# A change to a kernel

A Trainium2 kernel in Tile. Each change is traced through the code before it is run; then its result is given, and at the end why.

## The inputs

From the reference program:

~~~python
D_MODEL = 1024
BATCH = 1
SEQ = 512
DEPTH = 2
HEAD_DIM = 64
N_SLOTS = D_MODEL // HEAD_DIM
SB_HEADS = N_SLOTS // 2
SB_WIDTH = SB_HEADS * HEAD_DIM
DIFF_HEADS = N_SLOTS // 4
DIFF_VDIM = 2 * HEAD_DIM
DIFF_WIDTH = DIFF_HEADS * DIFF_VDIM
DIFF_QK_WIDTH = DIFF_HEADS * 2 * HEAD_DIM
EVEN_IN = 3 * SB_WIDTH + 2 * DIFF_QK_WIDTH + DIFF_WIDTH
DIL_HEADS = N_SLOTS
ODD_IN = 3 * DIL_HEADS * HEAD_DIM
DIL_BRANCHES = ((128, 1), (512, 4), (2048, 16))
W_MAX = 2048
Q_BLOCK = 128
NUM_BUCKETS = 32
MAX_DISTANCE = 128
D_FF = 4 * D_MODEL
PLE_DIM = 256
N_EVEN = (DEPTH + 1) // 2
N_ODD = DEPTH // 2
NORM_EPS = 1e-6
SUBLN_EPS = 1e-5
NEG = -1e30
kernel_name = "hybrid_stickbreak_diff_dilated_trunk"
_drawn_inputs = setup_inputs
def setup_inputs(seed: int = 0) -> dict:
    key = jax.random.key(seed)
    ks = jax.random.split(key, 24)
    nrm = jax.random.normal
    f32 = jnp.float32
    D = D_MODEL
    return {
        "x": nrm(ks[0], (BATCH, SEQ, D), f32),
        "p": nrm(ks[1], (DEPTH, BATCH, SEQ, PLE_DIM), f32),
        "t5_table": 0.5 * nrm(ks[2], (NUM_BUCKETS, N_SLOTS), f32),
        "w_in_even": nrm(ks[3], (N_EVEN, D, EVEN_IN), f32) * D ** -0.5,
        "w_out_even": nrm(ks[4], (N_EVEN, SB_WIDTH + DIFF_WIDTH, D), f32) * (SB_WIDTH + DIFF_WIDTH) ** -0.5,
        "lambda_q1": 0.1 * nrm(ks[5], (N_EVEN, HEAD_DIM), f32),
        "lambda_k1": 0.1 * nrm(ks[6], (N_EVEN, HEAD_DIM), f32),
        "lambda_q2": 0.1 * nrm(ks[7], (N_EVEN, HEAD_DIM), f32),
        "lambda_k2": 0.1 * nrm(ks[8], (N_EVEN, HEAD_DIM), f32),
        "subln_g": 1.0 + 0.02 * nrm(ks[9], (N_EVEN, DIFF_VDIM), f32),
        "w_in_odd": nrm(ks[10], (N_ODD, D, ODD_IN), f32) * D ** -0.5,
        "w_out_odd": nrm(ks[11], (N_ODD, DIL_HEADS * HEAD_DIM, D), f32) * (DIL_HEADS * HEAD_DIM) ** -0.5,
        "norm_mix_g": 1.0 + 0.02 * nrm(ks[12], (DEPTH, D), f32),
        "norm_mlp_g": 1.0 + 0.02 * nrm(ks[13], (DEPTH, D), f32),
        "w_mlp_up": nrm(ks[14], (DEPTH, D, D_FF), f32) * D ** -0.5,
        "w_mlp_down": nrm(ks[15], (DEPTH, D_FF, D), f32) * D_FF ** -0.5,
        "norm_ple_g": 1.0 + 0.02 * nrm(ks[16], (DEPTH, D), f32),
        "w_ple_gate": nrm(ks[17], (DEPTH, D, D), f32) * D ** -0.5,
        "w_ple_proj": nrm(ks[18], (DEPTH, PLE_DIM, D), f32) * PLE_DIM ** -0.5,
        "final_norm_g": 1.0 + 0.02 * nrm(ks[19], (D,), f32),
    }
def setup_inputs(seed=0):
    import zlib
    import numpy as np
    out = dict(_drawn_inputs(seed))
    spreads = {}
    factors = {'lambda_q1': 8.0,
     'lambda_k2': 2.956,
     'subln_g': 5.209,
     'norm_mix_g': 2.82,
     'norm_mlp_g': 2.744,
     'norm_ple_g': 8.0,
     'final_norm_g': 2.841}
    for name, (base, spread) in spreads.items():
        noise = np.random.default_rng([zlib.crc32(name.encode()), seed]).standard_normal(out[name].shape)
        drawn = base * np.exp(spread * noise) if base else spread * noise
        out[name] = __import__('jax').numpy.asarray(drawn.astype(out[name].dtype))
    for name, factor in factors.items():
        out[name] = (out[name] * factor).astype(out[name].dtype)
    return out
~~~

## The kernel

This version passes the check below. Parts that the changes do not touch are left out, as marked.

~~~python
import math
from contextlib import ExitStack
from itertools import chain
import numpy as np
import concourse.bass as bass
import concourse.tile as tile
from concourse import mybir
from concourse.masks import make_identity
from concourse._compat import with_exitstack
F32 = mybir.dt.float32
F32R = mybir.dt.float32r
I32 = mybir.dt.int32
AF = mybir.ActivationFunctionType
ALU = mybir.AluOpType
AX = mybir.AxisListType
P = 128
D = 1024
S = 512
KT = D // P
QT = S // P
HD = 64
FF = 4 * D
PLE = 256
DEPTH = 2
NORM_EPS = 1e-6
SUBLN_EPS = 1e-5
LAMBDA_INIT = 0.8 - 0.6 * math.exp(-0.3 * 0)
BIG = 1e30
UL = 640
WARM = 10
PVLAG = 2
GROUPS = ((2, 3, 0, 1), (0, 1, 2, 3))
def _bucket(dist):
    n = np.maximum(dist, 0)
    nf = np.maximum(n, 1).astype(np.float32)
    large = 16 + (np.log(nf / np.float32(16)) / np.float32(math.log(8.0)) * np.float32(16)).astype(np.int32)
    return np.where(n < 16, n, np.minimum(large, 31))
def _consts():
    d = np.arange(UL) - P
    onehot = np.zeros((32, UL), np.float32)
    b = _bucket(d)
    onehot[b, np.arange(UL)] = 1.0
    offs = np.zeros((2, UL), np.float32)
    cnt = (
        ((d >= 0) & (d <= 128)).astype(np.int64)
        + ((d >= 0) & (d <= 512) & (d % 4 == 0))
        + ((d >= 0) & (d <= 2048) & (d % 16 == 0))
    )
    offs[0] = np.where(d >= 0, 0.0, BIG)
    offs[1] = np.where(cnt > 0, -np.log(np.maximum(cnt, 1)), BIG)
    return onehot, offs
# ... lines 52 to 57 left out
):
    nc = tc.nc
    uid = [0]
    def nm(s):
        uid[0] += 1
        return f"{s}_{uid[0]}"
    cpool = ctx.enter_context(tc.tile_pool(name="cpool", bufs=1))
    dpool = ctx.enter_context(tc.tile_pool(name="dpool", bufs=1, space=bass.MemoryType.DRAM))
    wpool = ctx.enter_context(tc.tile_pool(name="wpool", bufs=2))
    apool = ctx.enter_context(tc.tile_pool(name="apool", bufs=8))
    spool = ctx.enter_context(tc.tile_pool(name="spool", bufs=8))
    psum = ctx.enter_context(tc.tile_pool(name="psum", bufs=2, space=bass.MemoryType.PSUM))
    def const(shape, name, dtype=F32):
        return cpool.tile(shape, dtype, tag=name, name=name)
    T_BUFS = {"e": 5, "tmp": 1, "tmp2": 3}
    mix = []
    def t2k(tag, pool=None, dtype=F32):
        return (pool or (mix[0] if tag in ("tmp", "tmp2") else spool)).tile([P, S], dtype, tag=tag, name=nm(tag), bufs=T_BUFS.get(tag, 2))
    def col(name="c"):
        return spool.tile([P, 1], F32, tag="col", name=nm(name), bufs=24)
    PS_BUFS = {"mm": 2, "sc": 2, "tp": 2, "pv": 2}
    def ps(tag):
        return psum.tile([P, S], F32, tag=tag, name=nm(tag), bufs=PS_BUFS[tag])
    wide = ["mm", "mm", "sc", "sc", "tp", "tp", "pv", "pv"]
    wide_i = [0]
    def ps_wide():
        t = ps(wide[wide_i[0] % 8])
        wide_i[0] += 1
        return t
    lo_eng = [nc.gpsimd]
    def wload(src):
        raw = wpool.tile([P, src.shape[-1]], F32, tag="raw", name=nm("raw"), bufs=2)
        nc.sync.dma_start(raw, src)
        return raw
    def wsplit(raw, i, nk, n, pool=None):
        bufs = 3 if pool is None else 4
        hi = (pool or wpool).tile([P, nk, n], F32R, tag="wh", name=nm("wh"), bufs=bufs)
        lo = (pool or wpool).tile([P, nk, n], F32R, tag="wl", name=nm("wl"), bufs=bufs)
        src = raw[:, i * nk * n:(i + 1) * nk * n].rearrange("p (k c) -> p k c", k=nk)
        nc.scalar.activation(hi, src, AF.Copy)
        if lo_eng[0] is nc.gpsimd:
            for x in range(2):
                kx = slice(x * nk // 2, (x + 1) * nk // 2)
                nc.gpsimd.tensor_tensor(lo[:, kx], src[:, kx], hi[:, kx].bitcast(F32), op=ALU.subtract)
        else:
            nc.vector.tensor_tensor(lo, src, hi.bitcast(F32), op=ALU.subtract)
        return hi, lo
    def block(src, nk, n):
        raw = wload(src)
        return [wsplit(raw, i, nk, n) for i in range(src.shape[-1] // (nk * n))]
    warm_end = []
    def mm3(acc, lh, ll, rh, rl, start, stop):
        mm = nc.tensor.matmul(acc, lh, rh, start=start, stop=False)
        if warm_end:
            order(mm.ins, warm_end.pop())
        nc.tensor.matmul(acc, lh, rl, start=False, stop=False)
        nc.tensor.matmul(acc, ll, rh, start=False, stop=stop)
    def lin(acc, wh, wl, ahl, k0, nk, start=True, stop=True):
        for k in range(nk):
            ah, al = ahl[k0 + k]
            mm3(acc, wh[:, k], wl[:, k], ah, al, start and k == 0, stop and k == nk - 1)
    def lin_units(accs, ws, ahl, k0, nk, outer):
        pairs = [(i, k) for k in range(nk) for i in range(len(accs))] if outer else \
            [(i, k) for i in range(len(accs)) for k in range(nk)]
        for i, k in pairs:
            ah, al = ahl[k0 + k]
            mm3(accs[i], ws[i][0][:, k], ws[i][1][:, k], ah, al, k == 0, k == nk - 1)
            yield 2.0
    def run(units):
        for _ in units:
            pass
    LEAD = 8.0
    def interleave(units, total, steps):
        spent, at = -LEAD, 0
        for cost in units:
            spent += cost
            while at < len(steps) and at * (total - LEAD) < spent * len(steps):
                steps[at]()
                at += 1
        for step in steps[at:]:
            step()
    last_split = []
    def split_tile(src, scale=None, bufs=8):
        hi = apool.tile([P, S], F32R, tag="hi", name=nm("hi"), bufs=bufs)
        lo = apool.tile([P, S], F32R, tag="lo", name=nm("lo"), bufs=bufs)
        if scale is None:
            nc.scalar.activation(hi, src, AF.Copy)
            nc.vector.tensor_tensor(lo, src, hi.bitcast(F32), op=ALU.subtract)
        else:
            last_split[:] = [nc.scalar.activation(hi, src, AF.Copy, scale=scale).ins]
            nc.vector.scalar_tensor_tensor(lo, src, scale, hi.bitcast(F32), op0=ALU.mult, op1=ALU.subtract)
        return hi, lo
    ident = const([P, P], "ident")
    make_identity(nc, ident)
    ones_d = t2k("e")[:, 0:P]
    nc.vector.memset(ones_d, 1.0 / D)
    ones_r = const([P, P], "ones_r", F32R)
# ... lines 155 to 158 left out
    nc.vector.memset(eps_s, SUBLN_EPS)
    mask = t2k("e")[:, 0:P]
    nc.gpsimd.memset(mask, 0.0)
    nc.gpsimd.affine_select(
# ... lines 163 to 169 left out
    def rsqrt(y, t, mean, eps, eps_t, scale=1.0, tables=None):
        ln = nc.scalar.activation(y, mean, AF.Ln, bias=eps_t, scale=scale)
        if tables is not None:
            order(ln.ins, tables)
        nc.scalar.activation(y, y, AF.Exp, scale=-0.5)
        nc.vector.tensor_tensor(t, y, y, op=ALU.mult)
        nc.vector.scalar_tensor_tensor(t, mean, eps / scale, t, op0=ALU.add, op1=ALU.mult)
        nc.vector.scalar_tensor_tensor(y, t, 3.0 / scale, y, op0=ALU.subtract, op1=ALU.mult)
    def use_tables(after):
        ins = nc.scalar.preload_act_table_set("natural_log_exp_and_others").ins
        for a in after:
            order(ins, a)
        return ins
    def order(later, earlier):
        tc.add_manual_dep(
            later, earlier.name,
            mybir.DependencyInfo(mybir.DependencyClass.NoSync, mybir.DependencyReason.DATA),
            reason="activation tables")
    class Norm:
        def __init__(self, kind, layer):
            self.kind, self.layer, self.hl, self.acc = kind, layer, {}, None
        def done(self, k, stats=True):
            self.hl[k] = split_tile(h[k], gcol(self.kind, self.layer, k))
            if stats:
                self.stats(k)
        def stats(self, k, after=()):
            sq = t2k("e" if self.acc else "rstd")
            act = nc.scalar.activation(sq, h[k], AF.Square)
            for a in after:
                order(act.ins, a)
            if self.acc is None:
                self.acc = sq
            else:
                nc.vector.tensor_tensor(self.acc, self.acc, sq, op=ALU.add)
        def finish(self, tables=None):
            mp = ps("tp")
            hi, lo = t2k("e", dtype=F32R), t2k("e", dtype=F32R)
            nc.scalar.activation(hi, self.acc, AF.Copy)
            nc.vector.tensor_tensor(lo, self.acc, hi.bitcast(F32), op=ALU.subtract)
            nc.tensor.matmul(mp, ones_r, hi, start=True, stop=False)
            nc.tensor.matmul(mp, ones_r, lo, start=False, stop=True)
            rsqrt(self.acc, t2k("e"), mp, NORM_EPS, eps_n, tables=tables)
            return self.acc
        def parts(self):
            return [self.hl[k] for k in range(KT)]
    def newton(y, x, t):
        nc.vector.tensor_tensor(t, y, y, op=ALU.mult)
        nc.vector.scalar_tensor_tensor(t, t, -0.5, x, op0=ALU.mult, op1=ALU.mult)
        nc.vector.scalar_tensor_tensor(y, t, 1.5, y, op0=ALU.add, op1=ALU.mult)
    def rsqrt_cols(dst, x, t):
        nc.vector.tensor_scalar(dst.bitcast(I32), x.bitcast(I32), 1, None, op0=ALU.arith_shift_right)
        nc.vector.tensor_scalar(
            dst.bitcast(I32), dst.bitcast(I32), -1, 0x5F3759DF, op0=ALU.mult, op1=ALU.add)
        for _ in range(3):
            newton(dst, x, t)
    def tok_cols(rstd):
        rp = ps("tp")
        for t in range(QT):
            nc.tensor.transpose(rp[:, t * P:(t + 1) * P], rstd[:, t * P:(t + 1) * P], ident)
        rc = spool.tile([P, QT], F32, tag="rcol", name=nm("rcol"), bufs=2)
        nc.vector.tensor_scalar(rc, rp.rearrange("p (t c) -> p t c", c=P)[:, :, 0], -0.5, None, op0=ALU.mult)
        return rc
# ... lines 232 to 235 left out
    def gcol(kind, layer, k):
        j = 16 * kind + 8 * layer + k
        return gcols[:, j:j + 1]
# ... lines 239 to 243 left out
    raw0 = wpool.tile([P, 2 * KT * P], F32, tag="raw", name=nm("raw"), bufs=2)
    raw0v = raw0.rearrange("p (i k c) -> p i k c", i=2, k=KT)
    src0 = w_in[0, 0].rearrange("p (i k c) -> p i k c", i=2, k=KT)
    blk0 = [tuple(wpool.tile([P, KT, P], F32R, tag=t, name=nm(t), bufs=3) for t in ("wh", "wl")) for _ in range(2)]
# ... lines 248 to 253 left out
    for k in range(KT):
        norm.done(k, stats=False)
        if k in chunks:
            for i, (hi, lo) in enumerate(blk0):
                ck = chunks[k]
                nc.scalar.activation(hi[:, ck], raw0v[:, i, ck], AF.Copy)
                nc.vector.tensor_tensor(lo[:, ck], raw0v[:, i, ck], hi[:, ck].bitcast(F32), op=ALU.subtract)
    urow = dpool.tile([2, 16, UL], F32, tag="urow", name="urow")
    def prepare():
        a, b, c, d = (mix[0].tile([P, S], F32, tag="bias", name=nm("prep"), bufs=4) for _ in range(4))
        lamt = t2k("tmp")[:, 0:4 * HD].rearrange("p (j c) -> p j c", j=4)
        nc.sync.dma_start(d[0:32, 384:400], t5_table)
        nc.sync.dma_start(a[0:32], onehot[:, 0:512])
        nc.sync.dma_start(d[0:32, 0:128], onehot[:, 512:640])
        for l, m in enumerate((b, c)):
            nc.sync.dma_start(m[0:16], bass.AP(tensor=offs.tensor, offset=offs.offset + l * UL, ap=[[0, 16], [1, 512]]))
        nc.sync.dma_start(
            d[0:16, 128:384].rearrange("p (l c) -> p l c", l=2),
            bass.AP(tensor=offs.tensor, offset=offs.offset + 512, ap=[[0, 16], [UL, 2], [1, 128]]))
        nc.sync.dma_start(lamt, bass.AP(tensor=lambdas.tensor, offset=lambdas.offset, ap=[[0, P], [HD, 4], [1, HD]]))
        for c0, src, offm in ((0, a[0:32], (b[0:16], c[0:16])),
                              (512, d[0:32, 0:128], (d[0:16, 128:256], d[0:16, 256:384]))):
            up = ps("pv" if c0 == 0 else "tp")[0:16, 0:src.shape[-1]]
            nc.tensor.matmul(up, d[0:32, 384:400], src, start=True, stop=True)
            for l in range(2):
                nc.vector.scalar_tensor_tensor(offm[l], up, -1.0, offm[l], op0=ALU.mult, op1=ALU.add)
                nc.sync.dma_start(urow[l, :, c0:c0 + src.shape[-1]], offm[l])
        nc.vector.tensor_tensor(lamt[:, 0:2, :], lamt[:, 0:2, :], lamt[:, 2:4, :], op=ALU.mult)
        lsum = const([P, 2], "lsum")
        nc.vector.reduce_sum(lsum, lamt[:, 0:2, :], axis=AX.X)
        nc.scalar.activation(lsum, lsum, AF.Exp)
        nc.vector.tensor_tensor(neglam, lsum[:, 1:2], lsum[:, 0:1], op=ALU.subtract)
        nc.vector.tensor_scalar(neglam, neglam, -LAMBDA_INIT, None, op0=ALU.add)
        nc.vector.tensor_scalar(gsub, gcols[:, 48:49], -0.5 * (D // P) * (1.0 - LAMBDA_INIT), None, op0=ALU.mult)
    pjd = dpool.tile([DEPTH, KT, P, S], F32, tag="pjd", name="pjd")
    def ple_units(layer):
        raw = wpool.tile([P, 2 * KT * P], F32, tag="raw", name=nm("raw"), bufs=2)
        nc.sync.dma_start(raw[:, 0:2 * S].rearrange("p (k c) -> p k c", k=2), pT[layer].rearrange("k p c -> p k c"))
        ph, pl = wsplit(raw, 0, 2, S)
        raw = wload(w_proj[layer])
        for c in range(2):
            wh, wl = wsplit(raw, c, 2, 512)
            for i in range(4):
                acc = ps("mm")
                sl = slice(i * P, (i + 1) * P)
                for k in range(2):
                    if layer < DEPTH - 1:
                        mm3(acc, wh[:, k, sl], wl[:, k, sl], ph[:, k], pl[:, k], k == 0, k == 1)
                    else:
                        mm3(acc, ph[:, k, sl], pl[:, k, sl], wh[:, k], wl[:, k], k == 0, k == 1)
                    yield 2.0
                t = mix[0].tile([P, S], F32, tag="bias", name=nm("pjt"), bufs=4) if i % 2 else t2k("tmp2")
                nc.scalar.activation(t, acc, AF.Copy)
                nc.sync.dma_start(pjd[layer, 4 * c + i], t)
    KLB = 2
    kl_i = [0]
    def mixer(layer, norm, nxt):
        st = ExitStack()
        mpool = st.enter_context(tc.tile_pool(name=f"mpool{layer}", bufs=2))
        mix[:] = [mpool]
        klz = [[mpool.tile([P, S], F32R, tag=f"klz{s}{x}", name=nm("klz"), bufs=1) for x in range(KLB)]
               for s in range(2)]
        for x in range(KLB):
            nc.gpsimd.memset(klz[0][x][64:128].bitcast(F32), 0.0)
            nc.gpsimd.memset(klz[1][x][0:64].bitcast(F32), 0.0)
        NSLOT = 13
        pth = [mpool.tile([P, NSLOT, P], F32R, tag=f"pth{i}", name=nm("pth"), bufs=1) for i in range(2)]
        ptl = [mpool.tile([P, NSLOT, P], F32R, tag=f"ptl{i}", name=nm("ptl"), bufs=1) for i in range(2)]
        for t in pth + ptl:
            nc.gpsimd.memset(t[:, 11, :].bitcast(F32), 0.0)
        pt_i = [0]
        ahl = norm.parts()
        stat = {}
        def statistics():
            if not layer:
                for k in range(KT):
                    norm.stats(k, last_split)
            stat["rstd"] = norm.finish(use_tables(sig_tail) if layer else None)
        nblk = [0]
        def next_block():
            nblk[0] += 1
            return w_in[layer, nblk[0] - 1]
        first = []
        lead_in = ["sc", "sc", "mm", "mm", "pv", "tp"]
        oT = [mpool.tile([P, S], F32, tag=f"o{k}", name=nm("o"), bufs=1) for k in range(KT)]
        def project(g, cur):
            kind = "dil" if layer else ("sb" if g < 2 else "diff")
            start = not first
            first.append(g)
            v = mpool.tile([P, QT, 512], F32R, tag="v", name=nm("v"), bufs=2)
            def values():
                raw = wload(next_block())
                banks = [ps(lead_in.pop(0)) if start else ps("mm") for _ in range(QT // 2)]
                accs = [b[:, c:c + 256] for b in banks for c in (0, 256)]
                for half in range(2):
                    wh, wl = wsplit(raw, half, 4, 256)
                    if half and "rcol" not in stat:
                        stat["rcol"] = tok_cols(stat["rstd"])
                    for t in range(QT):
                        for k in range(4):
                            ah, al = ahl[4 * half + k]
                            tk = slice(t * P, (t + 1) * P)
                            mm3(accs[t], ah[:, tk], al[:, tk], wh[:, k], wl[:, k],
                                half == 0 and k == 0 and t % 2 == 0, half == 1 and k == 3 and t % 2 == 1)
                            yield 1.0
                        if half == 1 and t % 2 == 1:
                            evacuate_values(t - 1, accs[t - 1])
                            evacuate_values(t, accs[t])
            def evacuate_values(t, acc):
                sc = stat["rcol"][:, t:t + 1]
                if kind == "diff":
                    src = acc
                    vh, vl = v[:, t, 0:256], v[:, t, 256:512]
                else:
                    src = acc.rearrange("p (a c) -> p a c", a=4)
                    vv = v[:, t, :].rearrange("p (a b c) -> p a b c", a=4, b=2)
                    vh, vl = vv[:, :, 0, :], vv[:, :, 1, :]
                nc.scalar.activation(vh, src, AF.Copy, scale=sc)
                nc.vector.scalar_tensor_tensor(vl, src, sc, vh.bitcast(F32), op0=ALU.mult, op1=ALU.subtract)
            heads = []
            def queries_keys():
                qscale = -0.5 * HD ** -0.5 if kind == "sb" else 0.5 * HD ** -0.5
                qk, waiting = [], []
                for isq in (True, False):
                    src = next_block()
                    lo_eng[0] = nc.vector if start else nc.gpsimd
                    blk = blk0 if isq and start and not layer else block(src, KT, P)
                    lo_eng[0] = nc.gpsimd
                    accs = [ps(lead_in.pop(0)) if start else ps("mm") for _ in range(2)]
                    if start and isq:
                        yield from lin_units(accs, blk, ahl, 0, KT, True)
                        waiting = accs
                        continue
                    if start and not layer:
                        prepare()
                    for i, acc in enumerate(accs):
                        yield from lin_units([acc], [blk[i]], ahl, 0, KT, False)
                        if waiting:
                            statistics()
                            for x, held in enumerate(waiting):
                                evacuate(True, x, held, qk, qscale)
                            waiting = []
                        evacuate(isq, i, acc, qk, qscale)
            def evacuate(isq, i, acc, qk, qscale):
                rstd = stat["rstd"]
                f = t2k("tmp")
                nc.vector.scalar_tensor_tensor(f, acc, qscale if isq else -0.5, rstd, op0=ALU.mult, op1=ALU.mult)
                lower, upper = slice(0, 64), slice(64, 128)
                if isq:
                    qq = []
                    for a, b in ((lower, upper), (upper, lower)):
                        q = mpool.tile([P, S], F32R, tag="qq", name=nm("qq"), bufs=5)
                        nc.scalar.activation(q[a], f[a], AF.Copy)
                        nc.vector.tensor_tensor(q[b], f[a], q[a].bitcast(F32), op=ALU.subtract)
                        qq.append(q)
                    qk.append(qq)
                else:
                    for s, (a, b) in enumerate(((lower, upper), (upper, lower))):
                        kl = klz[s][kl_i[0] % KLB]
                        kh = mpool.tile([P, S], F32R, tag="kh", name=nm("kh"), bufs=5)
                        nc.scalar.activation(kh[a], f[a], AF.Copy)
                        nc.scalar.activation(kh[b], f[a], AF.Copy)
                        nc.vector.tensor_tensor(kl[a], f[a], kh[a].bitcast(F32), op=ALU.subtract)
                        heads.append((qk[i][s], kh, kl))
                    kl_i[0] += 1
            cur.extend((g, kind, v, heads))
            if start:
                yield from queries_keys()
                yield from values()
            else:
                yield from values()
                yield from queries_keys()
        def scores(hd, i, masked=False):
            q, kh, kl = hd
            n = max(256, P * (i + 1))
            sp = ps("sc")
            qs = slice(i * P, (i + 1) * P)
            nc.tensor.matmul(sp[:, 0:n], q[:, qs], kh[:, 0:n], start=True, stop=False)
            nc.tensor.matmul(sp[:, 0:n], q[:, qs], kl[:, 0:n], start=False, stop=not masked)
            if masked:
                nc.tensor.matmul(sp[:, qs], ident_r, sbmask, start=False, stop=True)
            return sp
        def load_bias(slot):
            bt = mpool.tile([P, S], F32, tag="bias", name=nm("bias"), bufs=4)
            src = bass.AP(tensor=urow.tensor, offset=urow.offset + (layer * 16 + slot) * UL + 1, ap=[[1, P], [1, S]])
            nc.sync.dma_start(bt, src)
            return bt
        def soft(hd, bt, i, s):
            n = P * (i + 1)
            sp = scores(hd, i)
            e = t2k("e")
            mn = col("mn")
            nc.vector.tensor_tensor_reduce(
                e[:, 0:n], sp[:, 0:n], bt[:, 0:n][:, ::-1], op0=ALU.add, op1=ALU.min,
                scale=1.0, scalar=3e38, accum_out=mn)
            nc.scalar.activation(e[:, 0:n], e[:, 0:n], AF.Exp, scale=-1.0, bias=mn, accum_out=s)
            return e
        def transpose(e, i):
            tp = ps("tp")
            for j in range(i + 1):
                nc.tensor.transpose(tp[:, j * P:(j + 1) * P], e[:, j * P:(j + 1) * P], ident)
            return tp
        def transposed(tp, i, pt):
            n = P * (i + 1)
            src = tp[:, 0:n].rearrange("p (j c) -> p j c", c=P)
            dh = pth[pt][:, i:i + 3 * i + 1:3, :]
            dl = ptl[pt][:, i:i + 3 * i + 1:3, :]
            nc.scalar.activation(dh, src, AF.Copy)
            nc.vector.tensor_tensor(dl, src, dh.bitcast(F32), op=ALU.subtract)
        def pv(parts):
            op = ps("pv")
            nmm = len(parts) * QT
            c = 0
            for j in range(QT):
                s0, q0 = (11, 256) if j == 3 else (4 * j, P * j)
                for stat, pt in parts:
                    mov = pt[:, s0:3 * j + 4, :].rearrange("p a b -> p (a b)")
                    nc.tensor.matmul(op[:, q0:S], stat(j), mov, start=c == 0, stop=c == nmm - 1)
                    c += 1
            return op
        def attend(g, kind, v, heads):
            LAG = 3
            nh = 2 if kind == "diff" else 4
            pts = [(pt_i[0] + x) % 2 for x in range(nh)]
            pt_i[0] += nh
            bias, ready = {}, {}
            def weights(x, i, evict):
                n = P * (i + 1)
                if kind == "diff":
                    if i == 0:
                        slot = 8 + 2 * (2 * (g - 2) + x)
                        bias[x] = [load_bias(slot + m) for m in range(2)]
                    s, r = (spool.tile([P, 2], F32, tag="cols", name=nm("cols"), bufs=12) for _ in range(2))
                    e0, e1 = (soft(heads[2 * x + m], bias[x][m], i, s[:, m:m + 1]) for m in range(2))
                    evict()
                    nc.vector.reciprocal(r, s)
                    nc.vector.tensor_scalar(
                        e1[:, 0:n], e1[:, 0:n], r[:, 1:2], neglam, op0=ALU.mult, op1=ALU.mult)
                    nc.vector.scalar_tensor_tensor(
                        e0[:, 0:n], e0[:, 0:n], r[:, 0:1], e1[:, 0:n], op0=ALU.mult, op1=ALU.add)
                    return e0
                if kind == "dil":
                    if i == 0:
                        bias[x] = load_bias(4 * g + x)
                    s, r = col("s"), col("r")
                    e = soft(heads[x], bias[x], i, s)
                    evict()
                    nc.vector.reciprocal(r, s)
                    nc.vector.tensor_scalar(e[:, 0:n], e[:, 0:n], r, None, op0=ALU.mult)
                    return e
                evict()
                sp = scores(heads[x], i, masked=True)
                e = t2k("e")
                kp = t2k("e")
                nc.scalar.activation(e[:, 0:n], sp[:, 0:n], AF.Sigmoid)
                sg = nc.scalar.activation(kp[:, 0:n], sp[:, 0:n], AF.Sigmoid, scale=-1.0)
                sig_tail[:] = [sg.ins]
                kr = kp[:, 0:n][:, ::-1]
                nc.vector.tensor_tensor_scan(kr, kr, kr, 1.0, op0=ALU.mult, op1=ALU.bypass)
                nc.vector.tensor_tensor(e[:, 0:n - 1], e[:, 0:n - 1], kp[:, 1:n], op=ALU.mult)
                return e
            def combine(x):
                hi, lo = pth[pts[x]], ptl[pts[x]]
                if kind == "diff":
                    vh = lambda j: v[:, j, P * x:P * x + P]
                    vl = lambda j: v[:, j, 256 + P * x:256 + P * x + P]
                    op = pv([(vh, hi), (vh, lo), (vl, hi)])
                    o = oT[2 * g + x]
                    nc.scalar.activation(o, op, AF.Copy)
                    return
                vs = lambda j: v[:, j, P * x:P * x + P]
                op = pv([(vs, hi), (vs, lo)])
                a = slice(64 * (x % 2), 64 * (x % 2) + 64)
                b = slice(64 - 64 * (x % 2), 128 - 64 * (x % 2))
                o = oT[2 * g + x // 2]
                nc.scalar.activation(o[a], op[b], AF.Copy)
                nc.vector.tensor_tensor(o[a], op[a], o[a], op=ALU.add)
            def subnorm(x):
                o = oT[2 * g + x]
                hi, rs, lo = t2k("tmp2", dtype=F32R), t2k("tmp2"), t2k("tmp2", dtype=F32R)
                nc.scalar.activation(rs, o, AF.Square)
                nc.scalar.activation(hi, rs, AF.Copy)
                nc.vector.tensor_tensor(lo, rs, hi.bitcast(F32), op=ALU.subtract)
                mp = ps("pv")
                nc.tensor.matmul(mp, ones_r, hi, start=True, stop=False)
                nc.tensor.matmul(mp, ones_r, lo, start=False, stop=True)
                rsqrt(rs, t2k("tmp2"), mp, SUBLN_EPS, eps_s, scale=float(D // P))
                nc.vector.scalar_tensor_tensor(o, o, gsub, rs, op0=ALU.mult, op1=ALU.mult)
            def step(n):
                m = n - LAG
                evict = lambda: None
                if 0 <= m < QT * nh:
                    tp = transpose(ready.pop(m), m % QT)
                    evict = lambda: transposed(tp, m % QT, pts[m // QT])
                if n < QT * nh:
                    ready[n] = weights(n // QT, n % QT, evict)
                else:
                    evict()
                m = n - LAG - PVLAG
                if m >= 0 and m % QT == QT - 1 and m // QT < nh:
                    combine(m // QT)
                m -= 2
                if kind == "diff" and m >= 0 and m % QT == QT - 1 and m // QT < nh:
                    subnorm(m // QT)
            return [(lambda n=n: step(n)) for n in range(QT * nh + LAG + PVLAG + 2 * (kind == "diff"))]
        groups = GROUPS[layer]
        tiles = [2 * g + d for g in groups for d in range(2)]
        ohl = []
        def spread(units, every):
            for x, cost in enumerate(units):
                if x % every == 0 and len(ohl) < 6:
                    ohl.append(split_tile(oT[tiles[len(ohl)]]))
                yield cost
        def out_first():
            for c in range(4):
                blk = block(w_outa[layer, c], 6, P)
                accs = [ps("mm") for _ in range(2)]
                for k, i in [(k, i) for k in range(6) for i in range(2)] if c == 0 else \
                        [(k, i) for i in range(2) for k in range(6)]:
                    if k == len(ohl):
                        ohl.append(split_tile(oT[tiles[k]]))
                    mm3(accs[i], blk[i][0][:, k], blk[i][1][:, k], *ohl[k], k == 0, k == 5)
                    yield 2.0
                    if k == 5:
                        nc.vector.tensor_tensor(h[2 * c + i], h[2 * c + i], accs[i], op=ALU.add)
        cur = []
        run(project(groups[0], cur))
        for n, g in enumerate(groups[1:]):
            steps = attend(*cur)
            cur = []
            if layer == 0 and n == 2:
                interleave(chain(ple_units(0), project(g, cur)), 132.0, steps)
            else:
                interleave(project(g, cur), 100.0, steps)
        if layer == 0:
            interleave(chain(spread(ple_units(1), 2), out_first()), 100.0, attend(*cur))
        else:
            interleave(out_first(), 72.0, attend(*cur))
        ohl += [split_tile(oT[k]) for k in tiles[6:8]]
        for c, (wh, wl) in enumerate(block(w_outb[layer], 2, 512)):
            for i in range(4):
                acc = ps_wide()
                cs = slice(i * P, (i + 1) * P)
                lin(acc, wh[:, :, cs], wl[:, :, cs], ohl, 6, 2)
                nc.vector.tensor_tensor(h[4 * c + i], h[4 * c + i], acc, op=ALU.add)
                nxt.done(4 * c + i)
        st.close()
    HW = S // 2
    T1, B11, T3, B21, B22, T2, T4 = range(7)
    def mlp(layer, fpool, norm, nxt):
        ahl = norm.parts()
        rstd = []
        NCH = 4
        sides = [[fpool.tile([P, S], F32, tag=f"side{x}{c}", name=nm("side"), bufs=1) for x in range(2)] for c in range(4)]
        hidden = {}
        def up(ch, c):
            blk = block(w_up[layer, 4 * ch + c], KT, P)
            accs = [ps_wide() for _ in range(2)]
            run(lin_units(accs, blk, ahl, 0, KT, ch == 0 and c == 0))
            if not rstd:
                rstd.append(norm.finish(use_tables(sig_tail) if layer == 0 else None))
            u = fpool.tile([P, 7, HW], F32, tag="u", name=nm("u"), bufs=1)
            uh = fpool.tile([P, 7, HW], F32R, tag="uh", name=nm("uh"), bufs=5)
            ul = fpool.tile([P, 7, HW], F32R, tag="ul", name=nm("ul"), bufs=5)
            for i, acc in enumerate(accs):
                ui = u[:, B11 + 2 * i:B11 + 2 * i + 2].rearrange("p a c -> p (a c)")
                nc.vector.scalar_tensor_tensor(ui, acc, 0.0, rstd[0], op0=ALU.max, op1=ALU.mult)
                nc.scalar.activation(ui, ui, AF.Square, scale=0.5)
            parts = slice(0, 7)
            if ch < NCH - 1:
                nc.vector.tensor_tensor(
                    u[:, T1:T3 + 1:2], u[:, B11:B22 + 1:3], u[:, T3:T3 + 1].to_broadcast([P, 2, HW]), op=ALU.subtract)
                nc.vector.scalar_tensor_tensor(
                    u[:, T2], u[:, T1], -1.0, u[:, B22], op0=ALU.mult, op1=ALU.subtract)
                nc.vector.scalar_tensor_tensor(
                    u[:, T4], u[:, T2], -1.0, u[:, B21], op0=ALU.mult, op1=ALU.subtract)
            else:
                parts = slice(B11, B22 + 1)
            nc.scalar.activation(uh[:, parts], u[:, parts], AF.Copy)
            nc.vector.tensor_tensor(ul[:, parts], u[:, parts], uh[:, parts].bitcast(F32), op=ALU.subtract)
            hidden[ch, c] = (uh, ul)
        def down(ch, c):
            raw = wload(w_down[layer, 4 * ch + c])
            rv = raw.rearrange("p (s k c) -> p s (k c)", s=4, k=4)
            A12, A22, S3, A11 = range(4)
            sums = fpool.tile([P, 3, S], F32, tag="sums", name=nm("sums"), bufs=1)
# ... lines 640 to 644 left out
            def split(src):
                n = src.shape[1]
                if n == 2:
                    hi, lo = (wpool.tile([P, 2, 4, P], F32R, tag=t, name=nm(t), bufs=3) for t in ("wh", "wl"))
                else:
                    hi, lo = (t2k("e", dtype=F32R).rearrange("p (s k c) -> p s k c", s=1, k=4) for _ in range(2))
                src = src.rearrange("p s (k c) -> p s k c", k=4)
                nc.scalar.activation(hi, src, AF.Copy)
                nc.vector.tensor_tensor(lo, src, hi.bitcast(F32), op=ALU.subtract)
                return hi, lo
            us = [hidden[ch, k] for k in range(4)]
            banks = [ps_wide() for _ in range(4)]
            def product(bank, half, w, x, t, start, stop):
                wh, wl = w
                acc = banks[bank][:, half * HW:half * HW + HW]
                for k, (uh, ul) in enumerate(us):
                    mm3(acc, wh[:, x, k], wl[:, x, k], uh[:, t], ul[:, t], start and k == 0, stop and k == 3)
            def total(x, bank):
                if ch == 0:
                    nc.scalar.activation(sides[c][x], banks[bank], AF.Copy)
                else:
                    nc.vector.tensor_tensor(sides[c][x], sides[c][x], banks[bank], op=ALU.add)
# ... lines 667 to 678 left out
            product(3, 0, w, 1, T4, True, True)
            nc.vector.tensor_tensor(h[2 * c + 1][:, 0:HW], h[2 * c + 1][:, 0:HW], banks[3][:, 0:HW], op=ALU.subtract)
        def side_sums(c):
            left, right = slice(0, HW), slice(HW, S)
            (s1t1, s2t2), (s3t3, a11b11) = ((x[:, left], x[:, right]) for x in sides[c])
            h11, h12, h21, h22 = (h[2 * c + i][:, x] for i in range(2) for x in (left, right))
            for dst, x, op in ((h11, a11b11, ALU.add), (s2t2, a11b11, ALU.add), (h12, s2t2, ALU.add), (s3t3, s2t2, ALU.add),
                               (h21, s3t3, ALU.subtract), (h12, s1t1, ALU.add), (s3t3, s1t1, ALU.add),
                               (h22, s3t3, ALU.subtract)):
                nc.vector.tensor_tensor(dst, dst, x, op=op)
        def down_last(c):
            blk = block(w_down[layer, 4 * (NCH - 1) + c], KT, P)
            uhl = [tuple(x[:, B11 + 2 * i:B11 + 2 * i + 2].rearrange("p a c -> p (a c)") for x in hidden[NCH - 1, k])
                   for k in range(4) for i in range(2)]
            for i in range(2):
                acc = ps_wide()
                lin(acc, blk[i][0], blk[i][1], uhl, 0, KT)
                nc.vector.tensor_tensor(h[2 * c + i], h[2 * c + i], acc, op=ALU.add)
                nxt.done(2 * c + i)
# ... lines 698 to 710 left out
    def ple_proj(layer, pool):
        pj = []
        for i in range(KT):
            t = pool.tile([P, S], F32, tag=f"pj{i}", name=nm("pj"), bufs=1)
            nc.sync.dma_start(t, pjd[layer, i])
            pj.append(t)
        return pj
    def ple_t(layer, fpool, pj, norm, nxt):
        ahl = norm.parts()
        for c in range(4):
# ... lines 721 to 725 left out
            for i, acc in enumerate(accs):
                k = 2 * c + i
                gt = t2k("gt", fpool)
                nc.vector.tensor_tensor(gt, acc, rstd, op=ALU.mult)
                sg = nc.scalar.activation(gt, gt, AF.Sigmoid, scale=-0.5)
# ... lines 731 to 734 left out
    def ple_final(layer, fpool, pj, norm):
        gb = fpool.tile([P, D], F32, tag="gb", name=nm("gb"), bufs=1)
# ... lines 737 to 739 left out
        for t in range(QT):
            ht = fpool.tile([P, D], F32, tag=f"ht{t}", name=nm("ht"), bufs=1)
# ... lines 742 to 747 left out
        ssq = [fpool.tile([P, 3], F32, tag=f"ssq{t}", name=nm("ssq"), bufs=1) for t in range(QT)]
        done = []
        def finish(t, r, after=()):
            cp = nc.scalar.activation(hk[t][:, 0:512], hk[t][:, 0:512], AF.Copy, scale=r)
            nc.sync.dma_start(out[0, t * P:(t + 1) * P, 0:512], hk[t][:, 0:512])
            sc = nc.vector.scalar_tensor_tensor(
                hk[t][:, 512:1024], hk[t][:, 512:1024], r, gb[:, 512:1024], op0=ALU.mult, op1=ALU.mult)
            if after:
                order(cp.ins, after[0].ins)
                order(sc.ins, after[1].ins)
            nc.sync.dma_start(out[0, t * P:(t + 1) * P, 512:1024], hk[t][:, 512:1024])
        for c in range(2):
# ... lines 760 to 766 left out
            def contract(t, b, i):
                tk = slice(t * P, (t + 1) * P)
                c0, n = parts[t][i]
                wh, wl = gw[b]
                for k in range(2):
                    ah, al = ahl[2 * b + k]
                    mm3(accs[t][i][:, 0:n], ah[:, tk], al[:, tk], wh[:, k, c0:c0 + n], wl[:, k, c0:c0 + n],
                        b == 0 and k == 0, b == 3 and k == 1)
# ... lines 775 to 780 left out
            for t in range(QT):
                last = c == 1 and t == QT - 1
                for i, (c0, n) in enumerate(parts[t]):
                    if c == 1:
                        for b in range(4):
                            contract(t, b, i)
                    gt = t2k("gt", fpool)[:, 0:n]
                    hs = hk[t][:, 512 * c + c0:512 * c + c0 + n]
                    sg = nc.scalar.activation(gt, accs[t][i][:, 0:n], AF.Sigmoid, scale=rcol[:, t:t + 1])
                    nc.vector.tensor_tensor(gt, gt, pj[4 * c + t][:, c0:c0 + n], op=ALU.mult)
                    ad = nc.vector.tensor_tensor(hs, hs, gt, op=ALU.add)
                    nc.scalar.activation(gt, hs, AF.Square, accum_out=ssq[t][:, c + i:c + i + 1])
                if c == 0:
                    nc.gpsimd.tensor_tensor(hk[t][:, 0:512], hk[t][:, 0:512], gb[:, 0:512], op=ALU.mult)
                    continue
                m, r, w = (spool.tile([P, 1], F32, tag="fin", name=nm("fin"), bufs=6) for _ in range(3))
# ... lines 797 to 799 left out
                if last:
                    tables = use_tables([sg.ins])
                    ln = nc.scalar.activation(r, sq[:, 2:3], AF.Ln, scale=1.0 / D, bias=m)
                    order(ln.ins, tables)
                    ex = nc.scalar.activation(r, r, AF.Exp, scale=-0.5)
# ... lines 805 to 809 left out
                if t < QT - 2:
                    finish(*done.pop())
        for t, r in done[::-1]:
            finish(t, r, () if t == QT - 1 else (ex, ad))
    sig_tail = []
    for layer in range(DEPTH):
# ... lines 816 to 818 left out
        with tc.tile_pool(name=f"fpool{layer}", bufs=1) as fpool:
            mlp(layer, fpool, n_mlp, n_ple)
        with tc.tile_pool(name=f"gpool{layer}", bufs=1) as gpool:
# ... lines 822 to 828 left out
def _pack(w, rows, c0, n, subs, split_rows=False):
    t = np.stack([w[r * P:(r + 1) * P, c0:c0 + n] for r in rows], axis=1)
    if split_rows:
        t = t.reshape(P, subs, len(rows) // subs, n)
    else:
        t = t.reshape(P, len(rows), subs, n // subs).transpose(0, 2, 1, 3)
    return t.reshape(P, -1)
def _pack4(w, r0, c0):
    t = w[r0 * P:(r0 + 8) * P, c0:c0 + 2 * P].reshape(4, 2, P, 2, P)
    return np.stack([t[:, j, :, i].transpose(1, 0, 2) for i, j in ((0, 1), (1, 1), (1, 0), (0, 0))], axis=1).reshape(P, -1)
# ... lines 839 to 881 left out
_OUTS = [((1, S, D), "float32")]
def kernel(**inputs):
    import concourse.bacc as _bacc
    import concourse.tile as _tile
    from concourse.bass_utils import run_bass_kernel_spmd as _run
    nc = _bacc.Bacc("TRN2", target_bir_lowering=False, num_devices=1)
    arrays, args = {}, []
    for name, a in _feeds({n: np.asarray(v) for n, v in inputs.items()}).items():
        arrays[f"in_{name}_dram"] = a
        args.append(nc.dram_tensor(f"in_{name}_dram", a.shape, mybir.dt.from_np(a.dtype), kind="ExternalInput").ap())
    for i, (shape, dtype) in enumerate(_OUTS):
        dt = mybir.dt.from_np(np.dtype(dtype))
        args.append(nc.dram_tensor(f"out_{i}_dram", shape, dt, kind="ExternalOutput").ap())
    with _tile.TileContext(nc) as tc:
# ... lines 896 to 899 left out
~~~

## The check

Each version is built for the chip and then run in the instruction-level simulator with its race detector on. The run must end, and the outputs must be finite and agree with the reference within bounds. A version can fail by a data race, a semaphore race, a deadlock, NaN or inf, wrong values, a read of memory that it has not written, or a refusal by the build. The simulator fills memory that was never written with NaN and refuses most reads of bytes that still belong to an earlier tile. Tile gives a tile its slot at its first write; tiles of one tag take their slots in the order in which the code first writes them, while other ready work may be reordered; a deadlock over slots is found when the kernel is built.

## Change 1, to the kernel above

~~~diff
--- before.py
+++ after.py
@@ -1,6 +1,6 @@
 import math
 from contextlib import ExitStack
-from itertools import chain
+from itertools import chain, islice
 import numpy as np
 import concourse.bass as bass
 import concourse.tile as tile
@@ -301,10 +301,12 @@
                         mm3(acc, wh[:, k, sl], wl[:, k, sl], ph[:, k], pl[:, k], k == 0, k == 1)
                     else:
                         mm3(acc, ph[:, k, sl], pl[:, k, sl], wh[:, k], wl[:, k], k == 0, k == 1)
-                    yield 2.0
-                t = mix[0].tile([P, S], F32, tag="bias", name=nm("pjt"), bufs=4) if i % 2 else t2k("tmp2")
+                    if k == 0:
+                        yield 2.0
+                t = mix[0].tile([P, S], F32, tag="bias", name=nm("pjt"), bufs=4)
                 nc.scalar.activation(t, acc, AF.Copy)
                 nc.sync.dma_start(pjd[layer, 4 * c + i], t)
+                yield 2.0
     KLB = 2
     kl_i = [0]
     def mixer(layer, norm, nxt):
@@ -336,7 +338,7 @@
         first = []
         lead_in = ["sc", "sc", "mm", "mm", "pv", "tp"]
         oT = [mpool.tile([P, S], F32, tag=f"o{k}", name=nm("o"), bufs=1) for k in range(KT)]
-        def project(g, cur):
+        def project(g, cur, extra=iter(())):
             kind = "dil" if layer else ("sb" if g < 2 else "diff")
             start = not first
             first.append(g)
@@ -394,6 +396,7 @@
                                 evacuate(True, x, held, qk, qscale)
                             waiting = []
                         evacuate(isq, i, acc, qk, qscale)
+                        yield from islice(extra, 4)
             def evacuate(isq, i, acc, qk, qscale):
                 rstd = stat["rstd"]
                 f = t2k("tmp")
@@ -476,7 +479,7 @@
             nh = 2 if kind == "diff" else 4
             pts = [(pt_i[0] + x) % 2 for x in range(nh)]
             pt_i[0] += nh
-            bias, ready = {}, {}
+            bias, ready, squares = {}, {}, {}
             def weights(x, i, evict):
                 n = P * (i + 1)
                 if kind == "diff":
@@ -519,7 +522,12 @@
                     vl = lambda j: v[:, j, 256 + P * x:256 + P * x + P]
                     op = pv([(vh, hi), (vh, lo), (vl, hi)])
                     o = oT[2 * g + x]
+                    hi, rs, lo = t2k("tmp2", dtype=F32R), t2k("tmp2"), t2k("tmp2", dtype=F32R)
+                    nc.scalar.activation(rs, op, AF.Square)
+                    nc.scalar.activation(hi, op, AF.Square)
                     nc.scalar.activation(o, op, AF.Copy)
+                    nc.vector.tensor_tensor(lo, rs, hi.bitcast(F32), op=ALU.subtract)
+                    squares[x] = (rs, hi, lo)
                     return
                 vs = lambda j: v[:, j, P * x:P * x + P]
                 op = pv([(vs, hi), (vs, lo)])
@@ -530,10 +538,7 @@
                 nc.vector.tensor_tensor(o[a], op[a], o[a], op=ALU.add)
             def subnorm(x):
                 o = oT[2 * g + x]
-                hi, rs, lo = t2k("tmp2", dtype=F32R), t2k("tmp2"), t2k("tmp2", dtype=F32R)
-                nc.scalar.activation(rs, o, AF.Square)
-                nc.scalar.activation(hi, rs, AF.Copy)
-                nc.vector.tensor_tensor(lo, rs, hi.bitcast(F32), op=ALU.subtract)
+                rs, hi, lo = squares.pop(x)
                 mp = ps("pv")
                 nc.tensor.matmul(mp, ones_r, hi, start=True, stop=False)
                 nc.tensor.matmul(mp, ones_r, lo, start=False, stop=True)
@@ -564,7 +569,7 @@
                 if x % every == 0 and len(ohl) < 6:
                     ohl.append(split_tile(oT[tiles[len(ohl)]]))
                 yield cost
-        def out_first():
+        def out_first(extra=iter(())):
             for c in range(4):
                 blk = block(w_outa[layer, c], 6, P)
                 accs = [ps("mm") for _ in range(2)]
@@ -576,17 +581,19 @@
                     yield 2.0
                     if k == 5:
                         nc.vector.tensor_tensor(h[2 * c + i], h[2 * c + i], accs[i], op=ALU.add)
+                        yield from islice(extra, 2)
         cur = []
         run(project(groups[0], cur))
         for n, g in enumerate(groups[1:]):
             steps = attend(*cur)
             cur = []
             if layer == 0 and n == 2:
-                interleave(chain(ple_units(0), project(g, cur)), 132.0, steps)
+                interleave(project(g, cur, ple_units(0)), 132.0, steps)
             else:
                 interleave(project(g, cur), 100.0, steps)
         if layer == 0:
-            interleave(chain(spread(ple_units(1), 2), out_first()), 100.0, attend(*cur))
+            extra = ple_units(1)
+            interleave(chain(spread(islice(extra, 8), 2), out_first(extra)), 100.0, attend(*cur))
         else:
             interleave(out_first(), 72.0, attend(*cur))
         ohl += [split_tile(oT[k]) for k in tiles[6:8]]
~~~

### Trace

1. The diff, in order.
- `islice` is imported.
- `ple_units`: the yields move (one after k == 0, one after the DMA), and the staging tile always uses tag `bias` (bufs 4). PSUM tag `mm` is involved.
- `project` gains `extra`, and four items are pulled after each `evacuate`. Tags `wh`, `wl`, `raw` and `mm` become interleaved.
- `attend` gains `squares`. In `combine`, the diff branch writes three `tmp2` tiles from `op`, and `subnorm` takes them by `squares.pop(x)`.
- `out_first` gains `extra`, with two items per finished accumulator.
- The call sites hand over `ple_units(0)` and `ple_units(1)`.

2. Are all PLE tiles still stored? `ple_units` has 2 values of c, 4 of i and 2 yields, so 16 yields. The last one follows the last `dma_start(pjd[...])`, and nothing comes after it. In `project(1)` the loop reaches `yield from islice(extra, 4)` for isq True i=0,1 and isq False i=0,1, which is 16 items. The `continue` path needs `start and isq`, and group 1 is not the start. In layer 0's end, 8 items go through `spread`. `out_first` offers 4*2*2 = 16 pulls for the 8 left. All eight `pjd` tiles of each layer are written. The default `iter(())` is shared but always empty, so the other calls add nothing.

3. Bank order of `mm` (2 slots). In `project`, `accs` makes both tiles at once, but acc1 is first written after two PLE tiles. A slot comes at first write, so the write order is acc0, ple, ple, acc1. acc0 is freed by its `evacuate`, and each PLE tile by its own `activation(t, acc, AF.Copy)`. A PLE acc does cross one yield (after k == 0), but the attend steps of group 0 use `sc`, `tp` and `pv` only. No cycle.
In `out_first`, c=0, k is the outer loop: at k=5, i=0, acc0 is complete and added into h, while acc1 still lacks k=5. The PLE tile takes acc0's bank and is evacuated, then acc1 finishes. Accumulation groups stay in separate banks, so no `start` clears another group's bits, which the Trainium skill's PSUM page says happens per bank and quadrant.

4. `wh`/`wl` (3 slots) in `project(1)`. Block A writes A0 and A1. acc0 uses up A0. PLE then writes ph into the third slot and its c=0 weights C into A0's. acc1 uses A1, and PLE i=2,3 finishes C. Block D writes D0 and D1 into the slots of A1 and C, while ph stays live. After D0 is used up, the c=1 weights E take its slot: live are ph, D1 and E, three.
This needs a free pool, not rotation, since rotation would hand D1 the slot of ph. Does the allocator do that? The description of the scheduler says slots come from the free pool. The original `subnorm` confirms it: rs, hi and lo fill three `tmp2` slots, and t must take a slot other than the first-written rs, still live through `rsqrt`.

5. `raw` (2 slots). The w_proj raw is now held from the c=0 split until the c=1 split, across block D's load. Live are w_proj and D's raw, two. D's raw is released by its own splits. In `out_first`, c=0 likewise holds w_proj plus its own raw, and E's split comes before the c=1 load. No shortage.

6. `wh` in `out_first`. After the first 8 PLE items, C is finished and ph is live. Block c=0 writes X0 and X1, three live. At k=5, i=0, X0 is finished and E takes its slot. After i=1, X1 is finished. Block c=1 now wants Y0 and Y1 with ph and E live: Y0 gets the third slot and Y1 has none. Is this a deadlock?
Y0 is released by the six k steps for i=0, since c>0 uses i outer. Those read Y0, `ohl` and a free `mm` bank, never Y1. Y1's first write therefore waits on work that does not depend on it, and ready work may be scheduled past it. `lo` on GpSimd is the same. Y1 then takes Y0's slot, acc1 runs, and PLE i=3 closes E and ph. Blocks c=2,3 have all three slots.
The printed tail already needs such passing: `nxt.done(6)` asks for a ninth `hi` of 8 while `ohl[6]` and `ohl[7]` await the last `lin`. So the wait resolves.

7. `ohl`. `spread` over 8 items with every=2 appends at x=0,2,4,6, so four tiles, where it used to reach six. In c=0 of `out_first`, `if k == len(ohl)` appends at k=4 and k=5 (i=0), before `*ohl[k]` is read. The tiles are 4,5,6,7,0,1 from groups 2, 3 and 0, all written by earlier attends. Six exist before c=1.

8. `tmp2` lifetime. For diff, nh=2: `combine(0)` at n=8, `subnorm(0)` at n=10, `combine(1)` at 12, `subnorm(1)` at 14; the range has 15 steps, so the last is n=14. Each pop finds its key, and only one triple is outstanding.
Could anything else take `tmp2` between 8 and 10? PLE no longer uses it, and `evacuate` uses `tmp`. At n=10 t is a fourth tile: hi and lo are freed by the two matmuls into mp, whose result t's computation follows. At n=12 the next rs finds freed slots. No cycle.

9. Values of the squares. `rs = Square(op)` and `hi = Square(op)` into F32R give the full square and its rounded form, and `lo = rs - hi` is the remainder as before. `o` is an fp32 copy of `op`, so squaring `op` equals squaring `o`. Each ScalarE instruction has one PSUM input and an SBUF output; VectorE reads two SBUF tiles. ScalarE reads of PSUM are legal. `rsqrt(rs, ...)` overwrites rs with Ln of mp only after the subtraction has read it; Tile tracks that write after read. The bank `op` is written complete before the three reads, and `mp` takes a `pv` bank of its own.

10. `bias` (4 slots). Layer 0 runs PLE beside attend(0) and attend(1), both `sb`, which load no bias. The diff bias tiles and `prepare`'s four are finished earlier in the code. Each staging tile is freed by its DMA. No tag grows in bufs or shape, so space is unchanged.

11. Omitted lines (_feeds, parts of mlp, down, ple_t, ple_final, kernel) are untouched; their consumers see the same `pjd`, h and norm objects. ScalarE's order against `sig_tail` is unchanged: the diff adds no Sigmoid.

12. Weighing: no fault found. The riskiest new access is Y1's first write with ph and E holding two of three `wh` slots. It is closed by `for k, i in ... [(k, i) for i in range(2) for k in range(6)]`, which uses Y0 up first. The pool order with ph live across block D is next. Small doubt remains over how the scheduler treats waiting first writes; the forecast is a pass.

Verdict before the run: it passes the check (chance of passing: 86 in 100).

### Result

The version passed the check. It also gave the right result on a Trainium2 chip.

## Why change 1 passed

A near version produced NaN or inf:

~~~text
NonfiniteError: pjd_179 has 65536 nan elements, 100%
~~~

From that version to this one:

~~~diff
--- before.py
+++ after.py
@@ -302,8 +302,10 @@
                     else:
                         mm3(acc, ph[:, k, sl], pl[:, k, sl], wh[:, k], wl[:, k], k == 0, k == 1)
-                    yield 2.0
+                    if k == 0:
+                        yield 2.0
                 t = mix[0].tile([P, S], F32, tag="bias", name=nm("pjt"), bufs=4)
                 nc.scalar.activation(t, acc, AF.Copy)
                 nc.sync.dma_start(pjd[layer, 4 * c + i], t)
+                yield 2.0
     KLB = 2
     kl_i = [0]
~~~

The easiest place to break was the tail of `ple_units`. `yield from islice(extra, 4)` stops at its fourth item and does not resume the generator. The four calls in group 1's `queries_keys` take 16 items, exactly what `ple_units(0)` yields (2 × 4 × 2). Code after the sixteenth yield never runs. Here the second yield stands after `nc.sync.dma_start(pjd[layer, 4 * c + i], t)`, so the eighth tile is copied and stored.

The near version yields straight after each k, so its sixteenth item comes after the last matmul. The copy and store for layer 0, c = 1, i = 3 are never traced, and `pjd[0, 7]` stays NaN until `ple_proj` reads it. The message gives 65536 elements, 128 × 512, which is one tile, and 100% of it; all of `pjd` would be 1048576. The tile index follows from the code, since the message does not print it. Layer 1 is not exposed: `out_first` offers 16 pulls for 8 remaining items, and the surplus pull runs the tail. The deciding rule is Python's generator semantics, from the code; the NaN fill is the checker's.

The trace in hindsight. The forecast was right. Step 2 decided it: it counted 16 yields against 16 pulls and saw that the last yield follows the last store, with nothing after it. It did not say that a yield before the store would lose a tile, and step 12 ranked the `wh` slots as riskiest instead of this exact count. Steps 4 and 6 rested on free-pool allocation and on ready work passing a blocked first write; the clean build and run settle both doubts for this code. Step 11 named the left-out lines without relying on them.

To carry over. When a generator with side effects is drained by fixed-size `islice` calls, count yields against pulls and check that no store stands after the last yield when the two are equal.
